# A change to a kernel

A Trainium2 kernel in raw Bass. Each change is traced through the code before it is run; then its result is given, and at the end why.

## The inputs

From the reference program:

~~~python
D_MODEL = 1024
BATCH = 1
SEQ = 512
DEPTH = 2
HEAD_DIM = 64
N_HEADS = D_MODEL // HEAD_DIM
MOBA_HEADS = N_HEADS // 4
DIL_HEADS = N_HEADS - MOBA_HEADS
SB_HEAD_DIM = 128
SB_HEADS = D_MODEL // SB_HEAD_DIM
MOBA_BLOCK = 256
MOBA_TOPK = 3
DILATED_PAIRS = ((128, 1), (512, 4), (2048, 16))
Q_BLOCK = 128
SB_GROUP_BLOCKS = 8
SB_CUM = 64
FFN_DIM = ((8 * D_MODEL // 3 + 127) // 128) * 128
CONV_WIDTH = 3
ROPE_THETA = 10000.0
LN_EPS = 1e-5
N_EVEN = (DEPTH + 1) // 2
N_ODD = DEPTH // 2
DEEPNORM_ALPHA = (2 * DEPTH) ** 0.25
DEEPNORM_BETA = (8 * DEPTH) ** -0.25
kernel_name = "hybrid_moba_dilated_stickbreak_convffn"
_drawn_inputs = setup_inputs
def setup_inputs(seed: int = 0) -> dict:
    key = jax.random.key(seed)
    ks = jax.random.split(key, 20)
    D, F = D_MODEL, FFN_DIM
    sd = D ** -0.5
    def qkv_weight(k0, n):
        a, b, c = jax.random.split(k0, 3)
        wq = jax.random.normal(a, (n, D, D), jnp.float32) * sd
        wk = jax.random.normal(b, (n, D, D), jnp.float32) * sd
        wv = jax.random.normal(c, (n, D, D), jnp.float32) * sd * DEEPNORM_BETA
        return jnp.concatenate([wq, wk, wv], axis=-1)
    return {
        "x": jax.random.normal(ks[0], (BATCH, SEQ, D), jnp.float32),
        "w_qkv_ab": qkv_weight(ks[1], N_EVEN),
        "w_o_ab": jax.random.normal(ks[2], (N_EVEN, D, D), jnp.float32) * sd * DEEPNORM_BETA,
        "w_qkv_c": qkv_weight(ks[3], N_ODD),
        "w_o_c": jax.random.normal(ks[4], (N_ODD, D, D), jnp.float32) * sd * DEEPNORM_BETA,
        "ln_mix_g": 1.0 + 0.02 * jax.random.normal(ks[5], (DEPTH, D), jnp.float32),
        "ln_mix_b": 0.02 * jax.random.normal(ks[6], (DEPTH, D), jnp.float32),
        "w_up": jax.random.normal(ks[7], (DEPTH, D, 2 * F), jnp.float32) * sd * DEEPNORM_BETA,
        "conv_w": jax.random.normal(ks[8], (DEPTH, CONV_WIDTH, 2 * F), jnp.float32) * CONV_WIDTH ** -0.5,
        "conv_b": 0.01 * jax.random.normal(ks[9], (DEPTH, 2 * F), jnp.float32),
        "w_down": jax.random.normal(ks[10], (DEPTH, F, D), jnp.float32) * F ** -0.5 * DEEPNORM_BETA,
        "ln_ffn_g": 1.0 + 0.02 * jax.random.normal(ks[11], (DEPTH, D), jnp.float32),
        "ln_ffn_b": 0.02 * jax.random.normal(ks[12], (DEPTH, D), jnp.float32),
    }
def setup_inputs(seed=0):
    import zlib
    import numpy as np
    out = dict(_drawn_inputs(seed))
    spreads = {}
    factors = {'conv_b': 29.443}
    for name, (base, spread) in spreads.items():
        noise = np.random.default_rng([zlib.crc32(name.encode()), seed]).standard_normal(out[name].shape)
        drawn = base * np.exp(spread * noise) if base else spread * noise
        out[name] = __import__('jax').numpy.asarray(drawn.astype(out[name].dtype))
    for name, factor in factors.items():
        out[name] = (out[name] * factor).astype(out[name].dtype)
    return out
~~~

## The kernel

This version passes the check below. Parts that the changes do not touch are left out, as marked.

~~~python
from contextlib import ExitStack
from itertools import chain
import concourse.bass as bass
from concourse import mybir
F32 = mybir.dt.float32
F32R = mybir.dt.float32r
ACT = mybir.ActivationFunctionType
ALU = mybir.AluOpType
P = 128
S, D, DEPTH = 512, 1024, 2
F = ((8 * D // 3 + 127) // 128) * 128
KD = D // P
KF = F // P
NT = S // P
# ... lines 15 to 18 left out
SB_SCALE = 128 ** -0.5
MOBA_SCALE = 64 ** -0.5
FORBID = 1e30
UNIT = D
N_V, N_QK, N_O, N_UP, N_DN = KD // 2, NPOS, KD // 2, KF, KF // 2
AT_V = 1
AT_QK = N_V
AT_O = AT_QK + N_QK
AT_UP = AT_O + N_O
# ... lines 28 to 34 stand in the diff
        def sb(name, shape, dt=F32, stack=ctx):
            return stack.enter_context(nc.sbuf_tensor(name, shape, dt))
        def sem(name):
            return ctx.enter_context(nc.semaphore(name))
        bank = [ctx.enter_context(nc.psum_tensor(f"bank{b}", [P, 512], F32)) for b in range(8)]
        w_raw = [sb(f"w_raw{s}", [P, 2 * UNIT]) for s in range(2)]
        w_hi = [sb(f"w_hi{s}", [P, 2 * UNIT], F32R) for s in range(2)]
        w_lo = [sb(f"w_lo{s}", [P, 2 * UNIT], F32R) for s in range(2)]
        xt_hi = sb("xt_hi", [P, KD, S], F32R)
        xt_lo = sb("xt_lo", [P, KD, S], F32R)
        a_hi = sb("a_hi", [P, KD, S], F32R)
        a_lo = sb("a_lo", [P, KD, S], F32R)
        x = sb("x", [P, NT, D])
        gain = sb("gain", [P, D])
        shift = sb("shift", [P, D])
        ident = sb("ident", [P, P])
        conv = sb("conv", [P, DEPTH * 2 * KF * 4])
        eps = sb("eps", [P, 1])
        stat = sb("stat", [P, NT, 10])
        with ExitStack() as st:
# ... lines 55 to 63 stand in the diff
                qc = sb("qc", [P, S], stack=ev)
# ... lines 65 to 71 stand in the diff
        with ExitStack() as st:
            h_all = sb("h_all", [P, KF, S], stack=st)
            cg = [sb(f"cg{s}", [P, S], stack=st) for s in range(2)]
            cv = [sb(f"cv{s}", [P, S], stack=st) for s in range(2)]
            sig = [sb(f"sig{s}", [P, S], stack=st) for s in range(2)]
        with ExitStack() as st:
            sb("below_ln", [P, KF, S], stack=st)
            ln_mul = sb("ln_mul", [P, D], stack=st)
            ln_junk = sb("ln_junk", [P, D], stack=st)
# ... lines 81 to 85 left out
        x_full = [sem(f"x_full{t}") for t in range(NT)]
# ... lines 87 to 91 left out
        set_ready = sem("set_ready")
        out_done = sem("out_done")
        def tap(l, tile, k):
            return conv[:, bass.ds((tile + l * 2 * KF) * 4 + k, 1)]
        class Phase:
            def __init__(self, tag, names):
                self.by = {n: sem(f"{tag}_{n}") for n in names.split()}
            def __getitem__(self, n):
# ... lines 100 to 106 stand in the diff
        U = [Phase(f"u{l}", "g_mm cg cv g1 gc sg m1 v1 vc h") for l in range(DEPTH)]
        DN = [Phase(f"d{l}", "a_hi a_lo") for l in range(DEPTH)]
        block = ctx.enter_context(nc.Block())
        def filled(c, it):
            return 16 * (c // 2 + it + 1)
        @block.sync
        def _(sp):
            sp.dma_start(w_raw[0][:, 0:UNIT], w_stream[0, :, 0:UNIT]).then_inc(first_full, 16)
            for t in range(NT):
# ... lines 116 to 121 left out
            sp.dma_start(masks[:, :, :], mask_in).then_inc(even_full, 16)
# ... lines 123 to 149 left out
            sp.wait_ge(out_done, 16 * NT)
        @block.gpsimd
        def _(pool):
            def rest(c, it=0):
                s = c % 2
                for u in range(2):
                    pool.wait_ge(hi_ready, 2 * (c + 2 * it) + u + 1)
                    part = slice(u * UNIT, (u + 1) * UNIT)
                    pool.tensor_tensor(w_lo[s][:, part], w_raw[s][:, part],
                                       w_hi[s][:, part].bitcast(F32), ALU.subtract).then_inc(lo_ready, 1)
            def rotate_q(slot, i):
                a = A[0]
                pool.wait_ge(a["q_sw"], 32 * (i + 1))
# ... lines 163 to 173 stand in the diff
                    rest(b + c)
                    if l == 0 and c == 1:
                        pool.wait_ge(even_full, 32)
                        rotate_q(0, 0)
                for sname in ("act", "dve"):
                    pool.wait_ge(V[l][sname], NT)
                def position(j, it, dense):
                    pool.wait_ge(w_used, b + AT_QK + 2 * it + j + 1)
                    pool.tensor_copy(v_pos[j % 2][:, :, :], v_all[:, :, bass.ds((2 * it + j) * P, P)])\
                        .then_inc(A[l]["v_pos"], 1)
                    rest(b + AT_QK + 2 + j, it)
                    if l == 0 and dense:
                        rotate_q((j + 1) % 2, 2 * it + j + 1)
# ... lines 187 to 199 left out
        def _(act):
            def heads(c, it=0, used=True):
# ... lines 202 to 204 left out
                act.activation(w_hi[c % 2][:, :], w_raw[c % 2][:, :], ACT.Copy).then_inc(hi_ready, 2)
            def unit_heads(c, u):
                act.wait_ge(raw_full[c % 2], filled(c, 0))
                act.wait_ge(w_used, c - 1)
                part = slice(u * UNIT, (u + 1) * UNIT)
                act.activation(w_hi[c % 2][:, part], w_raw[c % 2][:, part], ACT.Copy).then_inc(hi_ready, 1)
# ... lines 211 to 213 left out
            def xt_heads(i, t):
                act.wait_ge(T[i]["mm"], t + 1)
                for g in range(2):
                    act.activation(xt_hi[:, 4 * g:4 * g + 4, t * P:(t + 1) * P],
                                   bank[2 * t + g][:, :].rearrange("p (k q) -> p k q", k=4),
                                   ACT.Copy).then_inc(T[i]["hi"], 1)
            def norm_stats(i, t):
                n = N[i]
                act.wait_ge(n["mean"], t + 1)
                act.activation(ln_junk[:, :], x[:, t, :], ACT.Square, bias=stat[:, t, 2:3],
                               accum_out=stat[:, t, 3:4]).then_inc(n["sq"], 1)
                act.wait_ge(n["sq"], t + 1)
                act.activation(stat[:, t, 4:5], stat[:, t, 3:4], ACT.Ln, bias=eps[:, 0:1],
                               scale=1.0 / D).then_inc(n["lv"], 1)
                act.wait_ge(n["lv"], t + 1)
                act.activation(stat[:, t, 5:6], stat[:, t, 4:5], ACT.Exp, scale=-0.5).then_inc(n["y0"], 1)
            def values(l):
                for t in range(NT):
                    if t < NT - 1:
                        act.wait_ge(V[l]["rows"], t + 1)
                    else:
                        act.wait_ge(w_used, l * PER_LAYER + AT_QK + 1)
# ... lines 236 to 244 stand in the diff
                act.activation(a_hi[:, bass.ds(i, 1), :],
                               bank[6 + slot][:, :].rearrange("p (a q) -> p a q", a=1),
                               ACT.Copy).then_inc(a["ot_hi"], 1)
# ... lines 248 to 273 stand in the diff
                def soft_part(j):
                    g, L = 4 * i + j, (j + 1) * P
                    e = soft[j % 2][:, 0:L]
                    act.wait_ge(a["zm"], g + 1)
                    act.activation(e, bank[2 + j % 2][:, 0:L], ACT.Abs).then_inc(a["ab"], 1)
                    act.wait_ge(a["ab"], g + 1)
                    act.activation(e, e, ACT.Exp, scale=-1.0).then_inc(a["e1"], 1)
                    act.wait_ge(a["e1"], g + 1)
                    act.activation(e, e, ACT.Ln, bias=1.0).then_inc(a["ln"], 1)
# ... lines 283 to 289 stand in the diff
                    if j == 0:
                        heads(b + AT_QK + c + 2, it)
                    if j == 3:
# ... lines 293 to 299 stand in the diff
                    soft_part(j)
                    if j % 2:
                        weight_part(j - 1)
                weight_part(3)
                turn_out(a, 3, 4 * i + 3)
                if dense:
                    act.wait_ge(w_used, b + AT_QK + i + 2)
                    act.activation(ka[(c + 1) % 2][:, :], bank[1][:, :], ACT.Copy).then_inc(a["k_ok"], 1)
            act.dma_start(ident[:, :], ident_in).then_inc(ident_full, 16)
# ... lines 309 to 315 stand in the diff
            act.activation(w_hi[0][:, UNIT:2 * UNIT], w_raw[0][:, UNIT:2 * UNIT], ACT.Copy)\
                .then_inc(hi_ready, 1)
            xt_heads(0, 2)
            xt_heads(0, 3)
            heads(1, used=False)
            act.dma_start(conv[:, :], conv_in).then_inc(conv_full, 16)
            load_gain(0)
            for l in range(DEPTH):
                b = l * PER_LAYER
                if l == 0:
                    a = A[0]
                    act.wait_ge(a["q_mm"], 1)
                    act.activation(qc[:, :], bank[0][:, :], ACT.Copy, scale=-MOBA_SCALE).then_inc(a["q_cp"], 1)
                    act.wait_ge(w_used, b + 1)
                    act.activation(kc[:, :], bank[1][:, :], ACT.Copy).then_inc(a["k_cp"], 1)
                    body = even_body
                else:
                    a = A[1]
# ... lines 334 to 340 stand in the diff
                for c in range(2, AT_QK + 2):
                    heads(b + c)
                values(l)
                body(b, 0, 0, True, False)
                with act.Fori(0, 3) as it:
                    body(b, 1, it, True, True)
# ... lines 347 to 351 left out
                for i, after in ((2 * l, b + AT_O + 4), (2 * l + 1, b + PER_LAYER)):
                    if i % 2:
                        def chunk_heads(c, it=0, used=True):
# ... lines 355 to 358 left out
                            act.activation(a_hi[:, 2 * (c % 2):2 * (c % 2) + 2, :],
                                           h_all[:, bass.ds(2 * j, 2), :], ACT.Copy).then_inc(DN[l]["a_hi"], 1)
                        def up_body(c, it, first):
# ... lines 362 to 366 left out
                            act.activation(cg[s][:, :], bank[2 * s][:, :], ACT.Identity,
                                           bias=tap(l, f, 3),
                                           scale=tap(l, f, 2)).then_inc(u["cg"], 1)
# ... lines 370 to 372 left out
                            act.activation(cv[s][:, :], bank[2 * s + 1][:, :], ACT.Identity,
                                           bias=tap(l, f + KF, 3),
                                           scale=tap(l, f + KF, 2)).then_inc(u["cv"], 1)
# ... lines 376 to 410 left out
        def _(dve):
            def xt_rests(i, t):
                dve.wait_ge(T[i]["hi"], 2 * t + 2)
                for g in range(2):
                    part = xt_hi[:, 4 * g:4 * g + 4, t * P:(t + 1) * P]
# ... lines 416 to 418 left out
            def norm_sum(i, t):
# ... lines 420 to 424 left out
                for g in range(2):
                    dve.scalar_tensor_tensor(out=x[:, t, g * HALF:(g + 1) * HALF],
                                             in0=x[:, t, g * HALF:(g + 1) * HALF], scalar=ALPHA,
                                             in1=bank[2 * t + g][:, :], op0=ALU.mult, op1=ALU.add,
                                             accum_out=stat[:, t, g:g + 1]).then_inc(n["sum"], 1)
                dve.wait_ge(n["sum"], 2 * t + 2)
                dve.tensor_scalar(stat[:, t, 2:3], stat[:, t, 0:1], stat[:, t, 1:2], -1.0 / D,
                                  ALU.add, ALU.mult).then_inc(n["mean"], 1)
            def norm_mul(i, t):
# ... lines 434 to 439 left out
                dve.scalar_tensor_tensor(out=ln_mul[:, :], in0=x[:, t, :], scalar=stat[:, t, 2:3],
                                         in1=gain[:, :], op0=ALU.add, op1=ALU.mult).then_inc(n["mulg"], 1)
            def norm_out(i, t):
# ... lines 443 to 445 left out
                dve.tensor_scalar(v, stat[:, t, 3:4], 1.0 / D, EPS, ALU.mult, ALU.add).then_inc(n["va"], 1)
                dve.wait_ge(n["va"], t + 1)
                dve.wait_ge(n["y0"], t + 1)
                dve.scalar_tensor_tensor(out=w, in0=y0, scalar=v, in1=y0, op0=ALU.mult,
                                         op1=ALU.mult).then_inc(n["nt"], 1)
                dve.wait_ge(n["nt"], 3 * t + 1)
                dve.tensor_scalar(w, w, -0.5, 1.5, ALU.mult, ALU.add).then_inc(n["nt"], 1)
                dve.wait_ge(n["nt"], 3 * t + 2)
                dve.tensor_tensor(r, y0, w, ALU.mult).then_inc(n["nt"], 1)
                dve.wait_ge(n["nt"], 3 * t + 3)
                dve.wait_ge(n["mulg"], t + 1)
                dve.scalar_tensor_tensor(out=x[:, t, :], in0=ln_mul[:, :], scalar=r, in1=shift[:, :],
                                         op0=ALU.mult, op1=ALU.add).then_inc(n["xn"], 1)
            def norm(i):
                turn = i < 2 * DEPTH - 1
# ... lines 461 to 482 left out
            def rope_k_cos(a, s, i):
                dve.wait_ge(a["k_cp"], i + 1)
                dve.tensor_tensor(ka[s][:, :], kc[:, :], rope[:, 0, :], ALU.mult).then_inc(a["k_m"], 1)
            def rope_k_sin(a, s, i):
                dve.wait_ge(a["k_sw"], 32 * (i + 1))
# ... lines 488 to 498 stand in the diff
                dve.tensor_tensor(a_lo[:, bass.ds(i, 1), :],
                                  bank[6 + par][:, :].rearrange("p (a q) -> p a q", a=1),
# ... lines 501 to 537 stand in the diff
                    dve.wait_ge(a["s_mm"], 4 * i + j + 1)
                    z = bank[2 + j % 2][:, j * P:(j + 1) * P]
# ... lines 540 to 546 stand in the diff
                    dve.wait_ge(a["sp"], g + 1)
                    back = e[:, L - 1::-1]
                    dve.tensor_tensor_scan(r[:, L - 1::-1], back, back, 0.0, ALU.add,
                                           ALU.max).then_inc(a["sc"], 1)
                    dve.wait_ge(a["sc"], g + 1)
# ... lines 552 to 558 stand in the diff
                    if j % 2:
                        break_stick(j - 1)
# ... lines 561 to 572 stand in the diff
                if l == 0:
                    a = A[0]
                    dve.wait_ge(even_full, 32)
                    rope_k_cos(a, 0, 0)
                    rope_k_sin(a, 0, 0)
# ... lines 578 to 581 left out
                for t in range(NT):
                    if t < NT - 1:
                        dve.wait_ge(V[l]["rows"], t + 1)
                    else:
                        dve.wait_ge(w_used, l * PER_LAYER + AT_QK + 1)
                    dve.tensor_copy(v_all[:, t, HALF:D], bank[2 * t + 1][:, :]).then_inc(V[l]["dve"], 1)
# ... lines 588 to 594 left out
                def up_body(c, it):
                    f, u, s = c + 2 * it, U[l], c % 2
                    def convolve(ps, acc, tile, start, mid, end):
                        dve.wait_ge(start, f + 1)
                        dve.scalar_tensor_tensor(out=acc[:, 1:S], in0=ps[:, 0:S - 1],
                                                 scalar=tap(l, tile, 1), in1=acc[:, 1:S],
                                                 op0=ALU.mult, op1=ALU.add).then_inc(mid, 1)
                        dve.wait_ge(mid, f + 1)
                        dve.scalar_tensor_tensor(out=acc[:, 2:S], in0=ps[:, 0:S - 2],
                                                 scalar=tap(l, tile, 0), in1=acc[:, 2:S],
                                                 op0=ALU.mult, op1=ALU.add).then_inc(end, 1)
                    convolve(bank[2 * s], cg[s], f, u["cg"], u["g1"], u["gc"])
                    dve.wait_ge(u["sg"], f + 1)
                    dve.tensor_tensor(sig[s][:, :], sig[s][:, :], cg[s][:, :], ALU.mult).then_inc(u["m1"], 1)
# ... lines 609 to 611 left out
                    dve.tensor_tensor(h_all[:, bass.ds(f, 1), :],
                                      sig[s][:, :].rearrange("p (a q) -> p a q", a=1),
                                      cv[s][:, :].rearrange("p (a q) -> p a q", a=1), ALU.mult).then_inc(u["h"], 1)
                def chunk_rests(c, it=0):
                    j = c + 2 * it
                    dve.wait_ge(DN[l]["a_hi"], j + 1)
                    k = 2 * (c % 2)
                    dve.tensor_tensor(a_lo[:, k:k + 2, :], h_all[:, bass.ds(2 * j, 2), :],
                                      a_hi[:, k:k + 2, :].bitcast(F32), ALU.subtract).then_inc(DN[l]["a_lo"], 1)
# ... lines 621 to 632 left out
        def _(pe):
            def turn_x(i, t):
# ... lines 635 to 638 left out
                for k in range(KD):
                    mm = pe.transpose(bank[2 * t + k // 4][:, (k % 4) * P:(k % 4 + 1) * P],
                                      x[:, t, k * P:(k + 1) * P], ident[:, :])
                mm.then_inc(T[i]["mm"], 1)
            def row_tiles(steps, a, first_chunk, last, rows, visits, before=None, partial=False):
                for v, (t, m) in enumerate(visits):
                    if before:
                        before(t, m)
                    c, it, slot = steps[m]
                    s = c % 2
                    opens = m not in [n for _, n in visits[:v]]
                    frees = m not in [n for _, n in visits[v + 1:]] and not partial
                    for u in range(2):
                        if opens:
                            pe.wait_ge(lo_ready, 2 * (c + 2 * it) + u + 1)
                        hi = a[0][:, slot + u, t * P:(t + 1) * P]
                        lo = a[1][:, slot + u, t * P:(t + 1) * P]
                        first = first_chunk and m == 0 and u == 0
                        end = last and m == len(steps) - 1 and u == 1
                        for n, (lhs, w) in enumerate(((hi, w_hi), (hi, w_lo), (lo, w_hi))):
                            for g in range(2):
                                mm = pe.matmul(bank[2 * t + g][:, :], lhs,
                                               w[s][:, u * UNIT + g * HALF:u * UNIT + (g + 1) * HALF],
                                               start=first and n == 0, stop=end and n == 2)
                                if (u, n, g) == (1, 2, 1):
                                    if frees:
                                        mm.then_inc(w_used, 1)
                                    elif end:
                                        mm.then_inc(rows, 1)
                                yield mm
# ... lines 669 to 673 left out
            def col_unit(c, it, u, out_bank, tile_done, half=None, part=slice(None)):
                s = c % 2
                tok = slice(0, S) if half is None else slice(half * S // 2, (half + 1) * S // 2)
                todo = []
                for k in range(KD):
                    at = slice(u * UNIT + k * P, u * UNIT + (k + 1) * P)
                    todo += [(w_hi[s][:, at], xt_hi[:, k, tok]), (w_hi[s][:, at], xt_lo[:, k, tok]),
                             (w_lo[s][:, at], xt_hi[:, k, tok])]
                for n, (w, m) in list(enumerate(todo))[part]:
                    if n == 0:
                        pe.wait_ge(lo_ready, 2 * (c + 2 * it) + u + 1)
                    mm = pe.matmul(out_bank[:, tok], w, m, start=n == 0, stop=n == len(todo) - 1)
                    if n == len(todo) - 1 and half != 0:
                        mm.then_inc(w_used if u else tile_done, 1)
                    yield mm
            def first_columns(c, bank0, signal, i, meanwhile):
                for half in range(2):
                    pe.wait_ge(T[i]["lo"], NT * (half + 1))
                    for unit in range(2):
                        for _ in col_unit(c, 0, unit, bank[bank0 + unit], signal, half):
                            pass
                    if half == 0 and i > 0:
                        turn_x(i, 3)
# ... lines 697 to 773 stand in the diff
            for l in range(DEPTH):
                b = l * PER_LAYER
                def turning(i):
                    def before(t, n):
                        if t == NT - 1:
                            turn_x(i, n)
                    return before
                def first_v(t, _):
                    if t == 0:
                        if l == 0:
                            pe.wait_ge(A[l]["q_cp"], 1)
                            pe.wait_ge(A[l]["k_cp"], 1)
                        else:
                            pe.wait_ge(A[l]["q_ok"], 1)
                            pe.wait_ge(A[l]["k_ok"], 1)
                v_first = row_tiles([(b + AT_V, 0, 0)], (xt_hi, xt_lo), True, False, None,
                                    one_step[1:] + one_step[:1], first_v)
                def v_meanwhile():
                    for _ in range(12):
                        next(v_first)
                first_columns(b, 0, A[l]["q_mm"], 2 * l, v_meanwhile)
                for _ in v_first:
                    pass
                for c in range(1, N_V):
                    row_steps([(b + AT_V + c, 0, 2 * c)], (xt_hi, xt_lo), False, c == N_V - 1, V[l]["rows"],
                              one_step)
                pe.wait_ge(V[l]["act"], NT)
# ... lines 801 to 814 stand in the diff
                    if t == 3:
                        pe.wait_ge(A[l]["ot_lo"], NPOS)
                row_steps(out_steps[:2], (a_hi, a_lo), True, False, None,
                          [(t, n) for n in range(2) for t in (1, 2, 3)], last_output)
                row_steps(out_steps[2:], (a_hi, a_lo), False, True, N[2 * l]["rows"], last_two,
# ... lines 820 to 838 left out
                def down(pairs, first, last):
                    steps = [(b + AT_DN + c, it, 2 * (c % 2)) for c, it in pairs]
                    turn = turning(2 * l + 2) if last and l < DEPTH - 1 else None
                    def chunk(t, n):
# ... lines 843 to 848 left out
                        if t == 0:
                            c, it = pairs[n]
                            pe.wait_ge(DN[l]["a_lo"], c + 2 * it + 1)
# ... lines 852 to 860 left out
def launch_arrays(x, w_qkv_ab, w_o_ab, w_qkv_c, w_o_c, ln_mix_g, ln_mix_b,
# ... lines 862 to 866 left out
    def steps(units):
# ... lines 868 to 879 left out
        for part in (qk[:1], v, qk[1:], o, up, w_down[l].reshape(KF, P, D)):
# ... lines 881 to 892 left out
    masks = np.stack([dilated, np.where(dist >= 0, 0.0, FORBID)], axis=1)
# ... lines 894 to 911 left out
~~~

## The check

Each version is built for the chip and then run in the instruction-level simulator with its race detector on. The run must end, and the outputs must be finite and agree with the reference within bounds. A version can fail by a data race, a semaphore race, a deadlock, NaN or inf, wrong values, a read of memory that it has not written, or a refusal by the build. The simulator fills memory that was never written with NaN and refuses most reads of bytes that still belong to an earlier tile.

## Change 1, to the kernel above

~~~diff
--- before.py
+++ after.py
@@ -28,7 +28,7 @@
 AT_DN = AT_UP + N_UP
 PER_LAYER = AT_DN + N_DN
 STEPS = DEPTH * PER_LAYER
-EARLY = 12
+EARLY = (24, 12)
 def build(nc, x_in, w_stream, ident_in, rope_in, mask_in, tri_in, conv_in, ln_in, out):
     ctx = ExitStack()
     with ctx:
@@ -55,9 +55,9 @@
             v_all = sb("v_all", [P, NT, D], stack=st)
             v_pos = [sb(f"v_pos{s}", [P, NT, P], stack=st) for s in range(2)]
             probs_t = [sb(f"probs_t{h}", [P, NT, S], stack=st) for h in range(2)]
-            qa = [sb(f"qa{s}", [P, 2, S], stack=st) for s in range(2)]
+            qa = [sb(f"qa{s}", [P, S], stack=st) for s in range(2)]
             ka = [sb(f"ka{s}", [P, S], stack=st) for s in range(2)]
-            probs = [sb(f"probs{s}", [P, S], stack=st) for s in range(2)]
+            probs = [[sb(f"probs{h}{s}", [P, S], stack=st) for s in range(2)] for h in range(2)]
             with ExitStack() as ev:
                 rope = sb("rope", [P, 2, S], stack=ev)
                 masks = sb("masks", [P, 2, S], stack=ev)
@@ -65,7 +65,7 @@
                 qs = sb("qs", [P, S], stack=ev)
                 kc = sb("kc", [P, S], stack=ev)
                 ks = sb("ks", [P, S], stack=ev)
-                sm = sb("sm", [P, 2, 4], stack=ev)
+                sm = sb("sm", [P, 2, 2, 4], stack=ev)
             with ExitStack() as od:
                 soft = [sb(f"soft{s}", [P, S], stack=od) for s in range(2)]
                 tri = sb("tri", [P, P], stack=od)
@@ -100,7 +100,7 @@
                 return self.by[n]
         V = [Phase(f"v{l}", "rows act dve") for l in range(DEPTH)]
         both = "q_mm q_ok k_ok s_mm p_ok t_mm tev_a tev_v v_pos pv ot_hi ot_lo "
-        A = [Phase("a0", both + "q_cp k_cp q_sw k_sw q_m k_m s_rd ex rc"),
+        A = [Phase("a0", both + "q_cp k_cp q_sw k_sw q_m k_m s_rd ex rc p_ok1"),
              Phase("a1", both + "zm ab e1 ln sp sc rr")]
         N = [Phase(f"n{i}", "rows sum mean sq lv y0 va nt mulg xn") for i in range(2 * DEPTH)]
         T = [Phase(f"t{i}", "mm hi lo") for i in range(2 * DEPTH)]
@@ -163,11 +163,8 @@
                 for n, (t, tab) in enumerate(((qc, 0), (qs, 1))):
                     pool.tensor_tensor(t[:, :], t[:, :], rope[:, tab, :], ALU.mult).then_inc(a["q_m"], 1)
                 pool.wait_ge(a["q_m"], 2 * i + 2)
-                for h in range(2):
-                    part = slice(64 * h, 64 * h + 64)
-                    pool.tensor_tensor(qa[slot][part, h, :], qc[part, :], qs[part, :],
-                                       ALU.add).then_inc(a["q_ok"], 1)
-                    pool.wait_ge(a["q_ok"], 2 * i + h + 1)
+                pool.tensor_tensor(qa[slot][:, :], qc[:, :], qs[:, :], ALU.add).then_inc(a["q_ok"], 1)
+                pool.wait_ge(a["q_ok"], i + 1)
             for l in range(DEPTH):
                 b = l * PER_LAYER
                 for c in range(AT_QK + 2):
@@ -236,9 +233,8 @@
                     act.activation(v_all[:, t, 0:HALF], bank[2 * t][:, :], ACT.Copy).then_inc(V[l]["act"], 1)
             def turn_out(a, j, g):
                 act.wait_ge(a["t_mm"], g + 1)
-                qi = j % NT
-                act.activation(probs_t[j // NT][:, 0:qi + 1, qi * P:(qi + 1) * P],
-                               bank[4 + j % 2][:, 0:(qi + 1) * P].rearrange("p (k q) -> p k q", q=P),
+                act.activation(probs_t[0][:, 0:j + 1, j * P:(j + 1) * P],
+                               bank[4 + j % 2][:, 0:(j + 1) * P].rearrange("p (k q) -> p k q", q=P),
                                ACT.Copy).then_inc(a["tev_a"], 1)
             def out_heads(a, i, slot):
                 act.wait_ge(a["pv"], i + 1)
@@ -248,26 +244,39 @@
             def even_body(b, c, it, dense, before):
                 a = A[0]
                 i = c + 2 * it
-                for j in range(8):
-                    g = 8 * i + j
-                    if j == 2:
+                def exps(qi):
+                    L = (qi + 1) * P
+                    for h in range(2):
+                        act.wait_ge(a["s_rd"], 8 * i + 2 * qi + h + 1)
+                        e, m = probs[h][qi % 2][:, 0:L], sm[:, h, qi % 2, :]
+                        act.activation(e, e, ACT.Exp, bias=m[:, 0:1], scale=-1.0,
+                                       accum_out=m[:, 1:2]).then_inc(a["ex"], 1)
+                def divide(qi):
+                    e = probs[1][qi % 2][:, 0:(qi + 1) * P]
+                    act.wait_ge(a["rc"], 8 * i + 2 * qi + 2)
+                    act.activation(e, e, ACT.Copy, scale=sm[:, 1, qi % 2, 2:3]).then_inc(a["p_ok1"], 1)
+                def turned(qi):
+                    act.wait_ge(a["t_mm"], 4 * i + qi + 1)
+                    act.activation(probs_t[1][:, 0:qi + 1, qi * P:(qi + 1) * P],
+                                   bank[5][:, 0:(qi + 1) * P].rearrange("p (k q) -> p k q", q=P),
+                                   ACT.Copy).then_inc(a["tev_a"], 1)
+                for qi in range(NT):
+                    exps(qi)
+                    divide(qi)
+                    if qi == 0:
+                        if dense:
+                            act.wait_ge(a["q_mm"], i + 2)
+                            act.activation(qc[:, :], bank[0][:, :], ACT.Copy,
+                                           scale=-MOBA_SCALE).then_inc(a["q_cp"], 1)
                         if before:
                             out_heads(a, i - 1, (c - 1) % 2)
                         heads(b + AT_QK + c + 2, it)
-                    if j % 2 == 1 and j >= 3:
-                        turn_out(a, j - 2, g - 2)
-                    if j == 4 and dense:
-                        act.wait_ge(a["q_mm"], i + 2)
-                        act.activation(qc[:, :], bank[0][:, :], ACT.Copy, scale=-MOBA_SCALE).then_inc(a["q_cp"], 1)
-                    if j == 7 and dense:
+                    else:
+                        turned(qi - 1)
+                    if qi == 2 and dense:
                         act.wait_ge(w_used, b + AT_QK + i + 2)
                         act.activation(kc[:, :], bank[1][:, :], ACT.Copy).then_inc(a["k_cp"], 1)
-                    act.wait_ge(a["s_rd"], g + 1)
-                    L = (j % NT + 1) * P
-                    act.activation(probs[j % 2][:, 0:L], probs[j % 2][:, 0:L], ACT.Exp,
-                                   bias=sm[:, j % 2, 0:1], scale=-1.0,
-                                   accum_out=sm[:, j % 2, 1:2]).then_inc(a["ex"], 1)
-                turn_out(a, 7, 8 * i + 7)
+                turned(NT - 1)
             def odd_body(b, c, it, dense, before):
                 a = A[1]
                 i = c + 2 * it
@@ -283,7 +292,7 @@
                 def weight_part(j):
                     g, L = 4 * i + j, (j + 1) * P
                     act.wait_ge(a["rr"], g + 1)
-                    act.activation(probs[j % 2][:, 0:L], probs[j % 2][:, 0:L], ACT.Exp).then_inc(a["p_ok"], 1)
+                    act.activation(probs[0][j % 2][:, 0:L], probs[0][j % 2][:, 0:L], ACT.Exp).then_inc(a["p_ok"], 1)
                 for j in range(4):
                     if j == 2 and before:
                         out_heads(a, i - 1, (c - 1) % 2)
@@ -293,7 +302,7 @@
                         turn_out(a, 1, 4 * i + 1)
                         if dense:
                             act.wait_ge(a["q_mm"], i + 2)
-                            act.activation(qa[(c + 1) % 2][:, 0, :], bank[0][:, :], ACT.Copy,
+                            act.activation(qa[(c + 1) % 2][:, :], bank[0][:, :], ACT.Copy,
                                            scale=SB_SCALE).then_inc(a["q_ok"], 1)
                     if j == 2:
                         weight_part(1)
@@ -309,7 +318,7 @@
             act.preload_act_table_set("natural_log_exp_and_others")
             act.wait_ge(first_full, 16)
             act.activation(w_hi[0][:, 0:UNIT], w_raw[0][:, 0:UNIT], ACT.Copy).then_inc(hi_ready, 1)
-            act.wait_ge(set_ready, 5)
+            act.wait_ge(set_ready, 1)
             xt_heads(0, 0)
             xt_heads(0, 1)
             act.wait_ge(raw_full[0], 16)
@@ -334,7 +343,7 @@
                     act.wait_ge(N[1]["xn"], NT)
                     act.dma_start(tri[:, :], tri_in).then_inc(tri_full, 16)
                     act.wait_ge(a["q_mm"], 1)
-                    act.activation(qa[0][:, 0, :], bank[0][:, :], ACT.Copy, scale=SB_SCALE).then_inc(a["q_ok"], 1)
+                    act.activation(qa[0][:, :], bank[0][:, :], ACT.Copy, scale=SB_SCALE).then_inc(a["q_ok"], 1)
                     act.wait_ge(w_used, b + 1)
                     act.activation(ka[0][:, :], bank[1][:, :], ACT.Copy).then_inc(a["k_ok"], 1)
                     body = odd_body
@@ -488,11 +497,10 @@
                 dve.tensor_tensor(ks[:, :], ks[:, :], rope[:, 1, :], ALU.mult).then_inc(a["k_m"], 1)
                 dve.wait_ge(a["k_m"], 2 * i + 2)
                 dve.tensor_tensor(ka[s][:, :], ka[s][:, :], ks[:, :], ALU.add).then_inc(a["k_ok"], 1)
-            def turn_out(a, j, g):
+            def turn_out(a, j, h, b, g):
                 dve.wait_ge(a["t_mm"], g + 1)
-                qi = j % NT
-                dve.tensor_copy(probs_t[j // NT][:, 0:qi + 1, qi * P:(qi + 1) * P],
-                                bank[4 + j % 2][:, 0:(qi + 1) * P].rearrange("p (k q) -> p k q", q=P))\
+                dve.tensor_copy(probs_t[h][:, 0:j + 1, j * P:(j + 1) * P],
+                                bank[b][:, 0:(j + 1) * P].rearrange("p (k q) -> p k q", q=P))\
                     .then_inc(a["tev_v"], 1)
             def out_rests(a, i, par):
                 dve.wait_ge(a["ot_hi"], i + 1)
@@ -501,37 +509,33 @@
                                   a_hi[:, bass.ds(i, 1), :].bitcast(F32), ALU.subtract).then_inc(a["ot_lo"], 1)
             def even_body(c, it, dense, before, kind):
                 a, i = A[0], c + 2 * it
-                def bound(j):
-                    g, qi = 8 * i + j, j % NT
+                def bounds(qi):
                     L = (qi + 1) * P
-                    dve.wait_ge(a["s_mm"], g + 1)
-                    dve.memset(sm[:, j % 2, 3:4], 0.0)
-                    dve.tensor_tensor_reduce(probs[j % 2][:, 0:L], bank[2 + j % 2][:, 0:L],
-                                             masks[:, kind, S - L:S], 1.0, 3e38, ALU.add, ALU.min,
-                                             sm[:, j % 2, 0:1]).then_inc(a["s_rd"], 1)
-                def divide(j):
-                    g, L = 8 * i + j, (j % NT + 1) * P
-                    dve.wait_ge(a["ex"], g + 1)
-                    dve.reciprocal(sm[:, j % 2, 2:3], sm[:, j % 2, 1:2]).then_inc(a["rc"], 1)
+                    dve.wait_ge(a["s_mm"], 4 * i + qi + 1)
+                    for h in range(2):
+                        dve.memset(sm[:, h, qi % 2, 3:4], 0.0)
+                        dve.tensor_tensor_reduce(probs[h][qi % 2][:, 0:L], bank[2 + h][:, 0:L],
+                                                 masks[:, kind, S - L:S], 1.0, 3e38, ALU.add, ALU.min,
+                                                 sm[:, h, qi % 2, 0:1]).then_inc(a["s_rd"], 1)
+                def divide(qi):
+                    g, L = 8 * i + 2 * qi, (qi + 1) * P
+                    for h in range(2):
+                        dve.wait_ge(a["ex"], g + h + 1)
+                        dve.reciprocal(sm[:, h, qi % 2, 2:3], sm[:, h, qi % 2, 1:2]).then_inc(a["rc"], 1)
                     dve.wait_ge(a["rc"], g + 1)
-                    dve.tensor_scalar(probs[j % 2][:, 0:L], probs[j % 2][:, 0:L], sm[:, j % 2, 2:3], None,
-                                      ALU.mult).then_inc(a["p_ok"], 1)
-                for j in range(8):
-                    if j >= 2 and j % 2 == 0:
-                        turn_out(a, j - 2, 8 * i + j - 2)
-                    if j >= 2:
-                        divide(j - 1)
-                    bound(j)
-                    if j == 1:
-                        divide(0)
-                    if j == 2 and before:
+                    dve.tensor_scalar(probs[0][qi % 2][:, 0:L], probs[0][qi % 2][:, 0:L],
+                                      sm[:, 0, qi % 2, 2:3], None, ALU.mult).then_inc(a["p_ok"], 1)
+                for qi in range(NT):
+                    bounds(qi)
+                    divide(qi)
+                    if qi:
+                        turn_out(a, qi - 1, 0, 4, 4 * i + qi - 1)
+                    if qi == 0 and before:
                         out_rests(a, i - 1, (c - 1) % 2)
                 if dense:
                     rope_k_cos(a, (c + 1) % 2, i + 1)
-                divide(7)
-                turn_out(a, 6, 8 * i + 6)
-                if dense:
                     rope_k_sin(a, (c + 1) % 2, i + 1)
+                turn_out(a, NT - 1, 0, 4, 4 * i + NT - 1)
             def odd_body(c, it, dense, before, kind):
                 a, i = A[1], c + 2 * it
                 def mask_diagonal(j):
@@ -540,7 +544,7 @@
                     dve.tensor_tensor(z, z, tri[:, :], ALU.add).then_inc(a["zm"], 1)
                 def break_stick(j):
                     g, L = 4 * i + j, (j + 1) * P
-                    z, e, r = bank[2 + j % 2][:, 0:L], soft[j % 2], probs[j % 2]
+                    z, e, r = bank[2 + j % 2][:, 0:L], soft[j % 2], probs[0][j % 2]
                     dve.wait_ge(a["ln"], g + 1)
                     dve.scalar_tensor_tensor(out=e[:, 0:L], in0=z, scalar=0.0, in1=e[:, 0:L],
                                              op0=ALU.max, op1=ALU.add).then_inc(a["sp"], 1)
@@ -552,7 +556,7 @@
                     dve.tensor_tensor(r[:, 0:L], z, r[:, 0:L], ALU.subtract).then_inc(a["rr"], 1)
                 for j in range(4):
                     if j == 2:
-                        turn_out(a, 0, 4 * i)
+                        turn_out(a, 0, 0, 4, 4 * i)
                     if j == 2:
                         break_stick(1)
                     mask_diagonal(j)
@@ -561,12 +565,9 @@
                     if j == 2 and before:
                         out_rests(a, i - 1, (c - 1) % 2)
                 break_stick(3)
-                turn_out(a, 2, 4 * i + 2)
+                turn_out(a, 2, 0, 4, 4 * i + 2)
             dve.memset(eps[:, :], EPS).then_inc(set_ready, 1)
-            for s in range(2):
-                dve.memset(qa[s][P // 2:P, 0, :], 0.0).then_inc(set_ready, 1)
-                dve.memset(qa[s][0:P // 2, 1, :], 0.0).then_inc(set_ready, 1)
-            dve.wait_ge(set_ready, 5)
+            dve.wait_ge(set_ready, 1)
             for t in range(NT):
                 xt_rests(0, t)
             for l in range(DEPTH):
@@ -697,77 +698,119 @@
                         meanwhile()
             def project_early(a, l, b, c, it):
                 pe.wait_ge(a["q_ok" if l else "q_cp"], c + 2 * it)
-                yield from col_unit(b + AT_QK + c, it, 0, bank[0], None, part=slice(0, EARLY))
-            def project(a, b, c, it):
-                yield from col_unit(b + AT_QK + c, it, 0, bank[0], a["q_mm"], part=slice(EARLY, None))
+                yield from col_unit(b + AT_QK + c, it, 0, bank[0], a["q_mm"], part=slice(0, EARLY[l]))
+            def project(a, l, b, c, it):
+                yield from col_unit(b + AT_QK + c, it, 0, bank[0], a["q_mm"], part=slice(EARLY[l], None))
                 yield from col_unit(b + AT_QK + c, it, 1, bank[1], None)
-            def position(l, b, c, it, dense, early=False, filler=None):
-                a, i = A[l], c + 2 * it
+            def even_position(b, c, it, dense, early=False, filler=None):
+                a, i = A[0], c + 2 * it
                 par = c % 2
-                steps = 8 if l == 0 else 4
-                heads = 2 if l == 0 else 1
-                more = project(a, b, c + 1, it) if dense else filler
+                more = project(a, 0, b, c + 1, it) if dense else filler
                 if early:
-                    more = chain(more, project_early(a, l, b, c + 2, it))
-                if dense:
-                    share = (7, 6, 6, 6, 6, 5, 2, 3, 3) if l == 0 else (10, 11, 14, 9, 2)
-                else:
-                    share = (3,) * 8 + (0,) if l == 0 else (6,) * 4 + (0,)
+                    more = chain(more, project_early(a, 0, b, c + 2, it))
+                share = (8, 8, 9, 9, 9, 3) if dense else (4, 4, 5, 5, 5, 1)
+                def fill(n):
+                    for _ in range(share[n]):
+                        next(more, None)
+                def scores(qi):
+                    for k in range(qi + 1):
+                        for h in range(2):
+                            part = slice(64 * h, 64 * h + 64)
+                            mm = pe.matmul(bank[2 + h][:, k * P:(k + 1) * P],
+                                           qa[par][part, qi * P:(qi + 1) * P],
+                                           ka[par][part, k * P:(k + 1) * P], start=True, stop=True)
+                    mm.then_inc(a["s_mm"], 1)
+                def turn(qi):
+                    pe.wait_ge(a["p_ok"], 4 * i + qi + 1)
+                    pe.wait_ge(a["p_ok1"], 4 * i + qi + 1)
+                    if qi:
+                        pe.wait_ge(a["tev_v"], 4 * i + qi)
+                        pe.wait_ge(a["tev_a"], 4 * i + qi)
+                    for h in range(2):
+                        for k in range(qi + 1):
+                            mm = pe.transpose(bank[4 + h][:, k * P:(k + 1) * P],
+                                              probs[h][qi % 2][:, k * P:(k + 1) * P], ident[:, :])
+                    mm.then_inc(a["t_mm"], 1)
+                def weigh(qi):
+                    if qi == 0:
+                        pe.wait_ge(a["v_pos"], i + 1)
+                    pe.wait_ge(a["tev_v"], 4 * i + qi + 1)
+                    pe.wait_ge(a["tev_a"], 4 * i + qi + 1)
+                    for k in range(qi + 1):
+                        for h in range(2):
+                            part = slice(64 * h, 64 * h + 64)
+                            mm = pe.matmul(bank[6 + par][part, qi * P:(qi + 1) * P],
+                                           v_pos[par][:, k, part],
+                                           probs_t[h][:, k, qi * P:(qi + 1) * P],
+                                           start=k == 0, stop=k == qi)
+                    if qi == NT - 1:
+                        mm.then_inc(a["pv"], 1)
+                pe.wait_ge(a["q_ok"], i + 1)
+                pe.wait_ge(a["k_ok"], i + 1)
+                scores(0)
+                fill(0)
+                for qi in range(NT):
+                    if qi >= 2:
+                        weigh(qi - 2)
+                    if qi + 1 < NT:
+                        pe.wait_ge(a["s_rd"], 8 * i + 2 * qi + 2)
+                        scores(qi + 1)
+                    fill(qi + 1)
+                    turn(qi)
+                weigh(NT - 2)
+                fill(NT + 1)
+                weigh(NT - 1)
+                for _ in more:
+                    pass
+            def odd_position(b, c, it, dense, early=False, filler=None):
+                a, i = A[1], c + 2 * it
+                par = c % 2
+                more = project(a, 1, b, c + 1, it) if dense else filler
+                if early:
+                    more = chain(more, project_early(a, 1, b, c + 2, it))
+                share = (10, 11, 14, 9, 2) if dense else (6,) * 4 + (0,)
                 def fill(n):
                     for _ in range(n):
                         next(more, None)
                 def scores(j):
-                    h, qi = j // NT, j % NT
-                    pe.matmul(bank[2 + j % 2][:, 0:(qi + 1) * P], qa[par][:, h, qi * P:(qi + 1) * P],
-                              ka[par][:, 0:(qi + 1) * P], start=True, stop=True).then_inc(a["s_mm"], 1)
+                    pe.matmul(bank[2 + j % 2][:, 0:(j + 1) * P], qa[par][:, j * P:(j + 1) * P],
+                              ka[par][:, 0:(j + 1) * P], start=True, stop=True).then_inc(a["s_mm"], 1)
                 def turn(j):
-                    g, qi = steps * i + j, j % NT
-                    pe.wait_ge(a["p_ok"], g + 1)
+                    pe.wait_ge(a["p_ok"], 4 * i + j + 1)
                     if j >= 2:
-                        ev, n = (a["tev_v"], j // 2) if j % 2 == 0 else (a["tev_a"], j // 2)
-                        pe.wait_ge(ev, steps // 2 * i + n)
-                    for kj in range(qi + 1):
-                        mm = pe.transpose(bank[4 + j % 2][:, kj * P:(kj + 1) * P],
-                                          probs[j % 2][:, kj * P:(kj + 1) * P], ident[:, :])
+                        pe.wait_ge(a["tev_v"] if j % 2 == 0 else a["tev_a"], 2 * i + j // 2)
+                    for k in range(j + 1):
+                        mm = pe.transpose(bank[4 + j % 2][:, k * P:(k + 1) * P],
+                                          probs[0][j % 2][:, k * P:(k + 1) * P], ident[:, :])
                     mm.then_inc(a["t_mm"], 1)
-                def weigh(h, *tiles):
-                    if (h, tiles[0]) == (0, 0):
+                def weigh(*tiles):
+                    if tiles[0] == 0:
                         pe.wait_ge(a["v_pos"], i + 1)
-                    dh = P // heads
                     for qi in tiles:
-                        pe.wait_ge(a["tev_a"] if qi % 2 else a["tev_v"],
-                                   steps // 2 * i + (h * NT + qi) // 2 + 1)
-                        for kj in range(qi + 1):
-                            mm = pe.matmul(bank[6 + par][h * dh:(h + 1) * dh, qi * P:(qi + 1) * P],
-                                           v_pos[par][:, kj, h * dh:(h + 1) * dh],
-                                           probs_t[h][:, kj, qi * P:(qi + 1) * P],
-                                           start=kj == 0, stop=kj == qi)
-                    if (h, qi) == (heads - 1, NT - 1):
+                        pe.wait_ge(a["tev_a"] if qi % 2 else a["tev_v"], 2 * i + qi // 2 + 1)
+                        for k in range(qi + 1):
+                            mm = pe.matmul(bank[6 + par][:, qi * P:(qi + 1) * P], v_pos[par][:, k, :],
+                                           probs_t[0][:, k, qi * P:(qi + 1) * P],
+                                           start=k == 0, stop=k == qi)
+                    if qi == NT - 1:
                         mm.then_inc(a["pv"], 1)
-                pe.wait_ge(a["q_ok"], heads * (i + 1))
+                pe.wait_ge(a["q_ok"], i + 1)
                 pe.wait_ge(a["k_ok"], i + 1)
                 scores(0)
                 scores(1)
-                for j in range(steps):
+                for j in range(NT):
                     fill(share[j])
-                    if l == 0 and j == 5:
-                        weigh(0, 0, 1)
-                    if l == 0 and j == 6:
-                        weigh(0, 2, 3)
-                    if l == 0 and j == 7:
-                        weigh(1, 0)
-                    if l == 1 and j == 3:
-                        weigh(0, 0, 1)
+                    if j == 3:
+                        weigh(0, 1)
                     turn(j)
-                    if j + 2 < steps:
+                    if j + 2 < NT:
                         scores(j + 2)
-                if l == 0:
-                    weigh(1, 1)
-                weigh(heads - 1, 2)
-                fill(share[steps])
-                weigh(heads - 1, 3)
+                weigh(2)
+                fill(share[NT])
+                weigh(3)
                 for _ in more:
                     pass
+            positions = (even_position, odd_position)
             pe.wait_ge(ident_full, 16)
             for t in range(NT):
                 turn_x(0, t)
@@ -801,14 +844,15 @@
                 pe.wait_ge(V[l]["dve"], NT)
                 for _ in project_early(A[l], l, b, 1, 0):
                     pass
-                position(l, b, 0, 0, True, True)
+                position = positions[l]
+                position(b, 0, 0, True, True)
                 with pe.Fori(0, 2) as it:
-                    position(l, b, 1, it, True, True)
-                    position(l, b, 2, it, True, True)
-                position(l, b, 5, 0, True, True)
-                position(l, b, 6, 0, True)
+                    position(b, 1, it, True, True)
+                    position(b, 2, it, True, True)
+                position(b, 5, 0, True, True)
+                position(b, 6, 0, True)
                 out_steps = [(b + AT_O + c, 0, 2 * c) for c in range(N_O)]
-                position(l, b, 7, 0, False, filler=row_tiles(out_steps[:2], (a_hi, a_lo), True, False,
+                position(b, 7, 0, False, filler=row_tiles(out_steps[:2], (a_hi, a_lo), True, False,
                                                              None, [(0, 0), (0, 1)], partial=True))
                 pe.wait_ge(A[l]["ot_lo"], 2 * 2)
                 def last_output(t, _):
~~~

### Trace

1. The hunks, in order.
 - `EARLY` becomes `(24, 12)`, indexed by layer.
 - `qa` shrinks to [P, S]; `probs` becomes 2×2 buffers; `sm` gains an axis [P, 2, 2, 4].
 - `p_ok1` is added to `a0`.
 - `rotate_q` adds once over all partitions; `q_ok` counts one per position.
 - ACT `turn_out` and `even_body`: `exps`, `divide`, `turned`; touches `probs`, `sm`, `probs_t[1]`, banks 0, 1, 5, and moves the `q_cp` copy to qi 0 and `k_cp` to qi 2.
 - `probs[0]` and 2-D `qa` in the odd layer; `set_ready` 5 to 1.
 - DVE `turn_out` takes h and bank; `even_body` gets `bounds` and `divide`; the RoPE of K precedes the last `turn_out`; the `qa` memsets go.
 - PE: `position` splits into even and odd; scores use K=64 row halves into banks 2 and 3.

2. Space. Fixed part: 49152 for `w_*`, 65536 for `xt`/`a`, 16384 for `x`, 8192 for gain/shift, 512, 1408, 4, 160: 141348. The stack: 16384 + 4096 + 16384 + 4096 + 4096 + 8192 = 53248 (`qa` loses 4096, `probs` gains 4096), and `ev` 16384 + 64. Sum 211044, against about 208 KiB. Net growth is 32 bytes, so it fits. The FFN stack (45056 + 12288) is smaller.

3. Aliases. `probs` now starts at stack offset 45056, under `cg`/`cv` and `ln_mul`/`ln_junk`; `ka` falls under the tail of `h_all`. Can layer 0's norm hit a live `probs`? The norm follows N rows, which follow the `ot_lo` wait for NPOS, hence `pv` and every transpose. In layer 1, `probs[0]` is written after `ln`, whose ACT stream waited `N[1]["xn"], NT`. Ordered.

4. Removed memsets. They zeroed the other head's half of `qa`. Now `qa[slot][:, :]` is written whole by the Pool add, and scores read `qa[par][part, ...]` with `ka[par][part, ...]`, K=64 at partitions 0 or 64. Both operands start on the same legal row tile, and no unwritten byte is read. `set_ready` reaches 1 from the eps memset alone, and both printed waits ask for 1.

5. PSUM and row tiles. The Trainium skill's PSUM page warns that different row tiles may not write one bank together. Head 0 writes bank 2, head 1 bank 3; each 128-column write has start and stop. In `weigh`, heads interleave in bank 6+par, but on partitions 0:64 and 64:128: column tiles, disjoint quadrants. `start=k == 0` clears only that head's quadrants, and earlier qi groups are finished. Sound.

6. `s_mm` sits only on the last matmul, head 1. Does it cover head 0? The TensorE page states that matmuls complete in program order, and that one increment on the last tile suffices. `bounds(qi)` waits `4 * i + qi + 1`. For i=0: 1, 2, 3, 4; `s_rd` gives 2, 4, 6, 8. `scores(qi+1)` waits `8 * i + 2 * qi + 2`: 2, 4, 6. At i=1 `scores(0)` waits no `s_rd`, but `turn(3)` waited `p_ok` 4, which follows `ex` 8, which follows `s_rd` 8. Closed.

7. `sm`. qi=1, i=0: ACT exps wait `s_rd` 3 and 4; `ex` becomes 3, 4. DVE `divide(1)`, g=2, waits 3, reciprocal, 4, reciprocal; `rc` 3, 4. Then `wait_ge(a["rc"], g + 1)` is 3, head 0's own reciprocal, the one the scalar reads. ACT waits `rc` 4 before reading head 1's. At qi=2 slot 0 returns: has ACT's `divide(0)` finished reading column 2? DVE's `turn_out(0)` in iteration 1 waited `t_mm` 1, and `turn(0)` waited `p_ok1` 1. Yes. Column 1: ACT's new sum follows `s_rd` 5, issued after DVE's wait on `rc` 1; ACT itself waited `rc` 2.

8. `probs` reuse. `bounds(2)` overwrites `probs[h][0]`; that same `t_mm` 1 covers both heads' transposes. At the next position qi=0 and qi=1 follow `turn_out(3)`, `t_mm` 4i+4. The transposes read head 1 after `p_ok1`, head 0 after `p_ok`.

9. Banks 4 and 5. `turn(qi)` for qi≥1 waits both tev counters at 4i+qi; one increment per qi on each engine gives exactly that. For qi=0 the previous `weigh(3)` waited 4(i-1)+4. `weigh` waits both before reading `probs_t`. `probs_t` overwriting follows the new `t_mm`, after the old weighs in PE order.

10. `EARLY[0] = 24`. A column unit has 8·3 = 24 matmuls, so `project_early` reaches n=23 and increments `q_mm`; it now passes `a["q_mm"]`, so no None is hit. `project` then yields nothing for unit 0 and 24 for unit 1. Before position 0, `q_mm` is 2. At position i ACT waits `q_mm` i+2, produced in position i-1: available. Layer 1 keeps 12 + 12.

11. `qc`. `q_mm` i+2 now comes a position earlier, when PE had waited only `q_ok` i. Could ACT overwrite `qc` while Pool still reads it for q_i? The copy stands after `exps(0)`, which waits `s_rd` 8i+1, hence `s_mm`, hence PE's `q_ok` i+1. Closed there. Bank 0: `project_early` for c+2 waits `q_cp` i+2, so it starts after that copy. `qa[(j+1)%2]` is rewritten after `q_cp` j+2, thus after position j-1's scores.

12. Deadlock. PE's shares are 8, 8, 9, so the 25th step, in `fill(2)`, waits `q_cp` i+2 and `lo_ready` of chunk c+2. ACT reaches both at qi 0, needing only `scores(0)` and DVE's `divide(0)`; the weight it rounds needs a chunk consumed in position i-1. `k_cp` at qi 2 waits `w_used` for chunk i+1, reached by step 24, no later than `fill(2)`, and `turned(1)` needs `turn(1)` which follows it. The total is 46 of 48; the tail loop takes two. Position 6 has 24 steps, and `next(more, None)` tolerates the end. Position 7 has 24 filler steps and shares summing to 24; step 13 waits chunk 13's `lo_ready`, from ACT's qi 0.

13. DVE now holds `turn_out(3)` behind `rope_k_sin`, which waits `k_sw`, so PE's `weigh(3)` depends on the SP swap. The swap's SP lines are left out. On printed code `k_cp` precedes it without needing `weigh(3)`; no cycle shows.

14. `kc` and bank 1. ACT rewrites `kc` after `w_used` of chunk i+1, which PE issued after `k_ok` i+1: DVE's read is over. The next writer of bank 1 waits `k_ok` i+2, after the copy. `ka[(c+1)%2]` was last read in position i-1, before `s_mm` that DVE has met.

15. `v_pos` and bank 6+par. Pool's copy waits on chunk j's use, in position j-1, after position j-2's weighs. Bank 6+par is rewritten at qi 2, after `p_ok` of position i; DVE's `out_rests(i-2)` ran in position i-1, ahead on DVE's strict FIFO, and it waited `ot_hi`. The concurrent `out_rests(i-1)` reads the other bank.

16. Operands. ACT Copy with a [P,1] `scale`: the ScalarE page gives scale as an immediate or a per-partition pointer for ACTIVATE, and does not exclude Copy. Slicing `m[:, 0:1]` from a 2-D view is ordinary. Odd layer: DVE `turn_out(a, 2, 0, 4, ...)` uses bank 4, as `turn(2)` writes; ACT uses bank 5 for j 1, 3; tev waits `2 * i + j // 2` match two increments per engine.

17. Weighing: no fault is found. The riskiest access is ACT's earlier write to `qc`, closed by `act.wait_ge(a["s_rd"], 8 * i + 2 * qi + h + 1)`. What doubt remains lies in the unseen SP order and in how Copy takes a pointer scale. The forecast is a pass.

Verdict before the run: it passes the check (chance of passing: 82 in 100).

### Result

The version passed the check. It also gave the right result on a Trainium2 chip.

## Why change 1 passed

A near version failed with a data race:

~~~text
PsumBankConflict: PSUM bank conflict (core 0): PE WRITE(bank4) and the earlier DVE READ(bank4) both use PSUM bank 4, partitions 0-31, and nothing orders them: the earlier instruction is DVE instruction #35 and engine PE is only synchronized with DVE instructions through #34.
Prior Instruction I-1679 : DVE TensorCopy wait:S[a0_t_mm]>=1 out=[dt.float32@probs_t0_set:[[2048, 128], [1, 128]]] in=[dt.float32@bank4_set:[[512, 128], [1, 128]]]  update:S[a0_tev_v]++1
[cut]
~~~

From that version to this one:

~~~diff
--- before.py
+++ after.py
@@ -724,4 +724,7 @@
                     pe.wait_ge(a["p_ok"], 4 * i + qi + 1)
                     pe.wait_ge(a["p_ok1"], 4 * i + qi + 1)
+                    if qi:
+                        pe.wait_ge(a["tev_v"], 4 * i + qi)
+                        pe.wait_ge(a["tev_a"], 4 * i + qi)
                     for h in range(2):
                         for k in range(qi + 1):
~~~

The easiest place to break is `turn(qi)`, which reuses bank 4 for head 0 and bank 5 for head 1 on every `qi`.

Its `p_ok` and `p_ok1` waits do not cover the previous evacuation. DVE issues `divide(1)`, which raises `p_ok` to 2, before `turn_out(a, qi - 1, 0, 4, ...)`. ACT likewise issues `divide(1)` before `turned(0)`. `weigh(0)` comes only at qi=2 and asks for tev 1, while `turn(2)` needs 2.

The added `pe.wait_ge(a["tev_v"], 4 * i + qi)` and its `tev_a` twin close this. For qi=0 the previous position's `weigh(3)` already waited for 4i.

The near version lacks both waits. Its message names DVE instruction #35, I-1679, a TensorCopy from bank4 to `probs_t0` that waits `a0_t_mm>=1` and raises `a0_tev_v`: `turn_out` of qi 0. PE was ordered only through #34, likely the `p_ok` multiply of `divide(1)`. The PE write, cut from the message, is likely the first bank 4 transpose of `turn(1)`. The near version has the same gap on bank 5, but the message as shown reports only bank 4.

The rule stands in the message and the Trainium skill's PSUM page: two engines on one bank and quadrant must be ordered.

The trace in hindsight. The forecast was right. Step 9 decides it: it quotes the tev waits at 4i+qi for qi 1 to 3 and covers qi=0 by the earlier `weigh(3)`. It does not show that `p_ok` alone would be too weak, and step 17 ranks the `qc` copy as riskier; the near run shows bank 4 breaking once the waits are gone.



Recounted: 211044 bytes; 46 of 48 fill steps, the 25th in `fill(2)`; 24 filler steps at position 7; `q_mm` 2 before position 0.

Step 13 rested on left-out SP lines, as did the `qa` order in step 11; the run settles both for this build. It also settles the doubt, stated in step 17, about `ACT.Copy` with a pointer `scale`.

To carry over. When a reordering lets an engine signal its next result before it evacuates the PSUM bank of the last one, check that what the bank's next writer waits on, at its count, covers the evacuation, for each trip and for the first trip of the next round.
